# A change to a kernel

A Trainium2 kernel in raw Bass for eight cores. Each change is traced through the code before it is run; then its result is given, and at the end why.

## The inputs

From the reference program:

~~~python
D_MODEL = 1024
BATCH = 8
SEQ = 2048
DEPTH = 2
DEC_BATCH = 128
DEC_SEQ = 4
PAST_LEN = 16384
D_PLE = 256
EPS = 1e-6
A_GROUPS = 4
D_A = D_MODEL // 2
A_CH = D_A // A_GROUPS
CHUNK = 128
D_B = D_MODEL // 2
CONV_W = 3
C_GROUPS = 4
D_C = D_MODEL // 2
C_CH = D_C // C_GROUPS
POOL_WINDOWS = (2, 4, 8, 16)
MAX_WIN = 16
N_BRANCH = 3
SPLITS = (D_A, 2 * D_A, 2 * D_A + D_B, 2 * D_A + 2 * D_B, 2 * D_A + 3 * D_B, 2 * D_A + 3 * D_B + D_C)
D_IN_TOTAL = 2 * D_A + 3 * D_B + D_C + N_BRANCH * D_MODEL
D_FF = 2816
def setup_inputs(seed: int = 0) -> dict:
    key = jax.random.key(seed)
    ks = iter(jax.random.split(key, 48))
    def nrm(shape, scale):
        return jax.random.normal(next(ks), shape, jnp.float32) * scale
    def gain(shape):
        return 1.0 + nrm(shape, 0.05)
    L = DEPTH
    return {
        'x_prompt': nrm((BATCH, SEQ, D_MODEL), 1.0),
        'x_sample': nrm((DEC_BATCH, DEC_SEQ, D_MODEL), 1.0),
        'state_conv': nrm((L, DEC_BATCH, CONV_W - 1, D_B), 1.0),
        'state_pool': nrm((L, DEC_BATCH, MAX_WIN - 1, D_C), 1.0),
        'p_prompt': nrm((L, BATCH, SEQ, D_PLE), 1.0),
        'p_sample': nrm((L, DEC_BATCH, DEC_SEQ, D_PLE), 1.0),
        'g_ffn1': gain((L, D_MODEL)),
        'w_ffn1_up': nrm((L, D_MODEL, 2 * D_FF), D_MODEL ** -0.5),
        'w_ffn1_down': nrm((L, D_FF, D_MODEL), D_FF ** -0.5),
        'g_mix': gain((L, D_MODEL)),
        'w_in': nrm((L, D_MODEL, D_IN_TOTAL), D_MODEL ** -0.5),
        'a_ln_g': gain((L, D_A)),
        'a_ln_b': nrm((L, D_A), 0.02),
        'a_ws': nrm((L, A_GROUPS, CHUNK, CHUNK), 0.5 * CHUNK ** -0.5),
        'a_bs': 1.0 + nrm((L, A_GROUPS, CHUNK), 0.1),
        'a_out': nrm((L, D_A, D_MODEL), D_A ** -0.5),
        'b_conv': nrm((L, CONV_W, D_B), CONV_W ** -0.5),
        'b_out': nrm((L, D_B, D_MODEL), D_B ** -0.5),
        'c_w': nrm((L, C_GROUPS, C_CH, C_CH), C_CH ** -0.5),
        'c_scale': 1.0 + nrm((L, D_C), 0.1),
        'c_out': nrm((L, D_C, D_MODEL), D_C ** -0.5),
        'w_o': nrm((L, D_MODEL, D_MODEL), D_MODEL ** -0.5),
        'g_ffn2': gain((L, D_MODEL)),
        'w_ffn2_up': nrm((L, D_MODEL, 2 * D_FF), D_MODEL ** -0.5),
        'w_ffn2_down': nrm((L, D_FF, D_MODEL), D_FF ** -0.5),
        'g_ple': gain((L, D_MODEL)),
        'w_ple_gate': nrm((L, D_MODEL, D_MODEL), D_MODEL ** -0.5),
        'w_ple_proj': nrm((L, D_PLE, D_MODEL), D_PLE ** -0.5),
        'g_final': gain((D_MODEL,)),
    }
~~~

## The kernel

This version passes the check below. Parts that the changes do not touch are left out, as marked.

~~~python
import numpy as np
from contextlib import ExitStack
import concourse.bass as bass
import concourse.mybir as mybir
from concourse.bass_utils import run_bass_kernel_spmd
F32 = mybir.dt.float32
BF16 = mybir.dt.bfloat16
AF = mybir.ActivationFunctionType
ALU = mybir.AluOpType
L = 2
D = 1024
DFF = 2816
NF = DFF // 128
DIN = 6144
EPS = 1e-6
NSLOT = 4
SLOT_EL = 3072
NV = 48
TT = 1088
WARM_FFN, WARM_MIX, WARM_PLE, WARM_NSTAT, WARM_XLD = 50, 70, 60, 30, 15
HEAD = 2
STAT_LAG = 8
G_FFN1, G_MIX, G_FFN2, G_PLE, C_SCALE, B_CONV = 0, 8, 16, 24, 32, 36
MERGED = [16, 17, 18, 19, 20, 21, 0, 1]
GROUPS = [[(0, 512), (512, 512)], [(0, 384), (384, 384), (768, 320)]]
CGROUPS = [[(0, 512, "p"), (512, 512, "p")], [(0, 512, "p"), (512, 512, "p"), (1024, 64, "s")]]
NBLK = [8, 9]
def meeting(c0, n, groups):
    return [i for i, g in enumerate(groups) if g[0] < c0 + n and c0 < g[0] + g[1]]
def block(i):
    return i * 128, (64 if i == 8 else 128)
class Tally:
    def __init__(self):
        self.sems, self.value, self.after, self.make = {}, {}, {}, None
    def restart(self):
        self.value = {}
    def sem(self, name):
        if name not in self.sems:
            self.sems[name] = self.make(name)
        return self.sems[name]
    def tick(self, name, *key, by=1):
        self.value[name] = self.value.get(name, 0) + by
        self.after[name, key] = self.value[name]
        return self.sem(name), by
    def land(self, name, *key):
        return self.tick(name, *key, by=16)
    def done(self, name, *key):
        return self.sem(name), self.after.get((name, key), 1)
class Ring:
    def __init__(self):
        self.turn, self.held, self.at = 0, {}, {}
    def take(self, among, key, freed_by):
        i = among[self.turn % len(among)]
        self.turn += 1
        self.at[key] = (i, self.held.get(i))
        self.held[i] = freed_by
    def peek(self, among):
        i = among[self.turn % len(among)]
        return i, self.held.get(i)
class CountingWalk:
    def matmul(self, *a, **k):
        return self
    transpose = activation = tensor_tensor = tensor_scalar = scalar_tensor_tensor = matmul
    tensor_copy = memset = affine_select = dma_start = wait_ge = then_inc = matmul
class Waits:
    def __init__(self, e):
        self.e, self.seen = e, {}
    def wait_ge(self, sem, n):
        if self.seen.get(sem.num, 0) < n:
            self.seen[sem.num] = n
            self.e.wait_ge(sem, n)
def build_nc():
    nc = bass.Bass("TRN2", target_bir_lowering=False)
    def din(name, shape):
        return nc.dram_tensor(name, list(shape), F32, kind="ExternalInput").ap()
    def dout(name, shape):
        return nc.dram_tensor(name, list(shape), F32, kind="ExternalOutput").ap()
    xp = din("xp", [2048, D]); xs = din("xs", [64, D])
    sconv = din("sconv", [L, 32, 512]); spool = din("spool", [L, 240, 512])
# ... lines 80 to 94 left out
    T = Tally()
    tick, land, done = T.tick, T.land, T.done
    banks_ring, ringA, ringB, ringP = Ring(), Ring(), Ring(), Ring()
    bank_at, tmpA_at, tmpB_at, pooled_at = banks_ring.at, ringA.at, ringB.at, ringP.at
    slabs, slot_of, place_of = {}, {}, []
    def plan_slabs(t, l):
        def ffn(w):
            for f in range(NF):
                slabs["up", t, l, w, f] = [(w_up[w][l, :, f * 128:(f + 1) * 128], 8, 128),
                                           (w_up[w][l, :, DFF + f * 128:DFF + (f + 1) * 128], 8, 128)]
            for d in range(8):
                slabs["down", t, l, w, d] = [(w_dn[w][l, :, d * 128:(d + 1) * 128], NF, 128)]
        ffn(0)
        for s in range(2):
            slabs["u", t, l, s] = [(w_in[l, :, s * 256:(s + 1) * 256], 8, 256)]
        for s in range(2):
            slabs["v", t, l, s] = [(w_in[l, :, 512 + s * 256:512 + (s + 1) * 256], 8, 256)]
        for j in range(4):
            slabs["conv", t, l, j] = [(w_in[l, :, o + j * 128:o + (j + 1) * 128], 8, 128) for o in (1536, 2048, 1024)]
        for s in range(2):
            slabs["xc", t, l, s] = [(w_in[l, :, 2560 + s * 256:2560 + (s + 1) * 256], 8, 256)]
        for dp in range(4):
            slabs["out", t, l, dp] = [(o[l, :, dp * 256:(dp + 1) * 256], 4, 256) for o in (a_out, b_out, c_out)]
            for d in (2 * dp, 2 * dp + 1):
                slabs["gate", t, l, d] = [(w_in[l, :, 3072 + br * 1024 + d * 128:3072 + br * 1024 + (d + 1) * 128], 8, 128)
                                          for br in range(3)]
        for s in range(4):
            slabs["wo", t, l, s] = [(w_o[l, :, s * 256:(s + 1) * 256], 8, 256)]
        ffn(1)
        for hf in range(2):
            slabs["pp", t, l, hf] = [(w_pp[l, :, hf * 512:(hf + 1) * 512], 2, 512)]
            for s in (2 * hf, 2 * hf + 1):
                slabs["pg", t, l, s] = [(w_pg[l, :, s * 256:(s + 1) * 256], 8, 256)]
    for t in range(2):
        for l in range(L):
            plan_slabs(t, l)
    slab_order = list(slabs)
    steps = []
    stage_turn = [0]
    stage_hold = [("ws_cast",), ("bd_cast",)]
    def free_slab(key, event):
        if len(place_of) < len(slab_order):
            nxt = slab_order[len(place_of)]
            place_of.append(nxt)
            slot_of[nxt] = slot_of[key]
            steps.append(("load", nxt, event))
    def schedule():
        add = steps.append
        lag = []
        add(("setup",))
        for s in range(NSLOT):
            k = slab_order[s]
            place_of.append(k)
            slot_of[k] = s
            add(("load", k, None))
        for t in range(2):
            G, C = GROUPS[t], CGROUPS[t]
            ng = len(G)
            rot = list(range(8 - ng))
            def bank(key, freed_by, rot=rot):
                banks_ring.take(rot, key, freed_by)
            def warm(n, rot=rot):
                add(("warm", n) + banks_ring.peek(rot))
            def after_x(n, d, g, t=t):
                add(("sq", t, n, d, g))
                lag.append(("stat", t, n, d, g))
                if len(lag) > STAT_LAG:
                    add(lag.pop(0))
            def flush():
                while lag:
                    add(lag.pop(0))
            def norm(n, t=t, ng=ng):
                for g in range(ng):
                    if n == 0:
                        add(("sq0", t, g))
                        warm(WARM_NSTAT)
                        add(("stat0", t, g))
                    add(("rstd", t, n, g))
                    add(("apply", t, n, g))
            def ffn(l, w, t=t, ng=ng):
                n = 4 * l + 2 * w
                norm(n)
                warm(WARM_FFN)
                def up(f, g):
                    k = (t, l, w, f, g)
                    bank(("up_g",) + k, ("silu",) + k)
                    bank(("up_u",) + k, ("act",) + k)
                    ringA.take([0, 1], ("silu",) + k, ("act",) + k)
                    add(("up",) + k)
                for g in range(ng):
                    for f in range(HEAD):
                        up(f, g)
                for f in range(HEAD):
                    free_slab(("up", t, l, w, f), ("up_u", t, l, w, HEAD - 1, ng - 1))
                for f in range(HEAD, NF):
                    for g in range(ng):
                        up(f, g)
                    free_slab(("up", t, l, w, f), ("up_u", t, l, w, f, ng - 1))
                p_left = list(range(NBLK[t])) if w == 0 else []
                def pload():
                    i = p_left.pop(0)
                    bank(("ptr", t, l, i), ("pcopy", t, l, i))
                    add(("pload", t, l, i))
                for d in range(8):
                    for g in range(ng):
                        k = (t, l, w, d, g)
                        bank(("down",) + k, ("res",) + k)
                        add(("down",) + k)
                        after_x(n + 1, d, g)
                    free_slab(("down", t, l, w, d), ("down", t, l, w, d, ng - 1))
                    if p_left:
                        pload()
                while p_left:
                    pload()
                flush()
            def mixer(l, t=t, ng=ng):
                norm(4 * l + 1)
                warm(WARM_MIX)
                if t == 1:
                    for k in range(3):
                        bank(("sttr", l, k), ("stcopy", l, k))
                    add(("state", l, stage_hold[0], stage_hold[1]))
                    stage_hold[0], stage_hold[1] = ("sttr", l, 1), ("sttr", l, 2)
                for g in range(ng):
                    for j in range(4):
                        bank(("u", t, l, j, g), ("ugelu", t, l, j, g))
                        add(("u", t, l, j, g))
                for s in range(2):
                    free_slab(("u", t, l, s), ("u", t, l, 3, ng - 1))
                for i in range(NBLK[t]):
                    bank(("v", t, l, i), ("vgelu", t, l, i))
                    ringA.take([0, 1], ("vsq", t, l, i), ("vsq", t, l, i))
                    add(("v", t, l, i))
                for s in range(2):
                    free_slab(("v", t, l, s), ("v", t, l, NBLK[t] - 1))
                add(("vstats", t, l))
                v_left = list(range(NBLK[t]))
                for j in range(4):
                    add(("convh", t, l, j))
                    for c in range(len(C)):
                        k = (t, l, j, c)
                        bank(("cg",) + k, ("ccopy",) + k)
                        bank(("xb",) + k, ("cin",) + k)
                        bank(("bg",) + k, ("ybin",) + k)
                        ringA.take([0, 1], ("ccopy",) + k, ("cin",) + k)
                        ringB.take([0, 1], ("tap",) + k, ("ybin",) + k)
                        add(("conv",) + k)
                        if v_left:
                            add(("vn", t, l, v_left.pop(0)))
                    add(("convs", t, l, j))
                    free_slab(("conv", t, l, j), ("bg", t, l, j, len(C) - 1))
                while v_left:
                    add(("vn", t, l, v_left.pop(0)))
                pc_lag = []
                def pc():
                    k = pc_lag.pop(0)
                    bank(("pc",) + k, ("pcs",) + k)
                    add(("pc",) + k)
                for j in range(4):
                    add(("xch", t, l, j))
                    for c in range(len(C)):
                        k = (t, l, j, c)
                        bank(("xc",) + k, ("xccopy",) + k)
                        ringP.take([0, 1, 2, 3], ("pfin",) + k, ("pc",) + k)
                        add(("xc",) + k)
                        pc_lag.append(k)
                        if len(pc_lag) > 3:
                            pc()
                    add(("xcs", t, l, j))
                    if j % 2:
                        free_slab(("xc", t, l, j // 2), ("xc", t, l, j, len(C) - 1))
                while pc_lag:
                    pc()
                if t == 1:
                    for what in ("trc", "trp"):
                        bank((what, l, 0), (what + "_copy", l))
                        bank((what, l, 1), (what + "_copy", l))
                        add((what, l, stage_hold[1]))
                        stage_hold[1] = (what + "_out", l)
                for c in range(len(C)):
                    for j in range(4):
                        k = (t, l, j, c)
                        bank(("sg",) + k, ("sgb",) + k)
                        ringB.take([0, 1], ("sgb",) + k, ("sgmul",) + k)
                        add(("sgate",) + k)
                for dp in range(4):
                    for d in (2 * dp, 2 * dp + 1):
                        for g in range(ng):
                            ringB.take([0, 1], ("acc", t, l, d, g), ("mg", t, l, d, g, 2))
                            for br in range(3):
                                k = (t, l, d, g, br)
                                bank(("gate",) + k, ("gsig",) + k)
                                bank(("ybr",) + k, ("mgm",) + k)
                                ringA.take([0, 1], ("gsig",) + k, ("mg" if br else "mgm",) + k)
                                add(("merge",) + k)
                        free_slab(("gate", t, l, d), ("ybr", t, l, d, ng - 1, 2))
                    free_slab(("out", t, l, dp), ("ybr", t, l, 2 * dp + 1, ng - 1, 2))
                for d in range(8):
                    for g in range(ng):
                        bank(("wo", t, l, d, g), ("wores", t, l, d, g))
                        add(("wo", t, l, d, g))
                        after_x(4 * l + 2, d, g)
                    if d % 2:
                        free_slab(("wo", t, l, d // 2), ("wo", t, l, d, ng - 1))
                flush()
            def ple(l, t=t, ng=ng):
                norm(4 * l + 3)
                warm(WARM_PLE)
                for s in range(4):
                    for g in range(ng):
                        for d in (2 * s, 2 * s + 1):
                            k = (t, l, d, g)
                            bank(("pg",) + k, ("psig",) + k)
                            bank(("pp",) + k, ("pmul",) + k)
                            ringA.take([0, 1], ("psig",) + k, ("pmul",) + k)
                            ringB.take([0, 1], ("pmul",) + k, ("padd",) + k)
                            add(("ple",) + k)
                            after_x(4 * l + 4, d, g)
                    free_slab(("pg", t, l, s), ("pp", t, l, 2 * s + 1, ng - 1))
                    if s % 2:
                        free_slab(("pp", t, l, s // 2), ("pp", t, l, 2 * s + 1, ng - 1))
                flush()
            for i in range(NBLK[t]):
                si = stage_turn[0] % 2
                stage_turn[0] += 1
                warm(WARM_XLD)
                bank(("xtr", t, i, 0), ("xcpa", t, i))
                bank(("xtr", t, i, 1), ("xcpd", t, i))
                add(("xload", t, i, si, stage_hold[si]))
                stage_hold[si] = ("xtr", t, i, 1)
            for l in range(L):
                ffn(l, 0)
                mixer(l)
                ffn(l, 1)
                ple(l)
            norm(8)
            warm(WARM_FFN)
            for i in range(NBLK[t]):
                si = stage_turn[0] % 2
                stage_turn[0] += 1
                bank(("ytr", t, i, 0), ("ycpa", t, i))
                bank(("ytr", t, i, 1), ("ycpd", t, i))
                add(("ystore", t, i, si, stage_hold[si]))
                stage_hold[si] = (f"yout{si}", t, i)
    schedule()
    assert len(place_of) == len(slab_order)
    with ExitStack() as es:
        def sb(name, shape, dt=F32):
            return es.enter_context(nc.sbuf_tensor("sb_" + name, list(shape), dt))
        xT = sb("xT", [128, 8, TT])
        hT = sb("hT", [128, 8, TT], BF16)
        R = sb("R", [128, 22, TT], BF16)
        vbf = sb("vbf", [128, 9, 512], BF16)
        pT = sb("pT", [128, 2, TT], BF16)
        slots = [sb(f"slot{i}", [128, SLOT_EL], BF16) for i in range(NSLOT)]
        stage = [sb(f"stage{i}", [128, D]) for i in range(2)]
        pstage = [sb(f"pstage{i}", [128, 256]) for i in range(2)]
        tmpA = [sb(f"tmpA{i}", [128, 512]) for i in range(2)]
        tmpB = [sb(f"tmpB{i}", [128, 512]) for i in range(2)]
        msb = sb("ms", [128, 512])
        rstd = sb("rstd", [128, 512])
        cinp = sb("cinp", [128, 2 + 1024])
        cins = sb("cins", [128, 4, 96])
        xcb = sb("xcb", [128, 15 + 1024])
        xcs = sb("xcs", [128, 4, 304])
        lev = [sb(f"lev{i}", [128, 15 + 512]) for i in range(2)]
        pooled = [sb(f"pooled{i}", [128, 512], BF16) for i in range(4)]
        hist_c = sb("hist_c", [128, L, 4, 2])
        hist_p = sb("hist_p", [128, L, 4, 15])
        vs_f = sb("vs_f", [64, 512])
        vstat = sb("vstat", [128, 9, 8])
        vg_s = sb("vg_s", [64, 512])
        vtmp = sb("vtmp", [128, 512])
        ident = sb("ident", [128, 128]); mask = sb("mask", [128, 128])
        ones_bf = sb("ones_bf", [128, 128], BF16)
        scr = sb("scr", [128, 1]); epsb = sb("epsb", [128, 1])
        invcnt = sb("invcnt", [128, 4, 16])
        vec_sb = sb("vec_sb", [128, L * NV + 8])
        wsT_b = sb("wsT_b", [128, L * 4, 128], BF16)
        bd_b = sb("bd_b", [64, L * 4, 64], BF16)
        cw_b = sb("cw_b", [128, L, 4, 128], BF16)
        bias4 = sb("bias4", [128, L, 4 * 128]); biass = sb("biass", [128, L, 4 * 64])
        lng = sb("lng", [128, L, 512]); lnb = sb("lnb", [128, L, 512])
        banks = [es.enter_context(nc.psum_tensor(f"bank{i}", [128, 512], F32)) for i in range(8)]
        T.make = lambda name: es.enter_context(nc.semaphore("s_" + name))
        ones_f = tmpB[0][:, 0:128]
        wsT_f = stage[0][:, :].rearrange("p (g t) -> p g t", t=128)
        bd_f = stage[1][0:64, 0:512].rearrange("p (g t) -> p g t", t=64)
        def slab_views(key):
            out, off = [], 0
            for _, kc, c in slabs[key]:
                out.append(slots[slot_of[key]][:, off:off + kc * c].rearrange("p (k c) -> p k c", c=c))
                off += kc * c
            assert off <= SLOT_EL
            return out
        def slab_in(key):
            return done(f"slab{slot_of[key]}", key)
        def vcol(l, off, c):
            o = l * NV + off + c
            return vec_sb[:, o:o + 1]
        def gain_col(n, c):
            if n == 8:
                return vec_sb[:, L * NV + c:L * NV + c + 1]
            return vcol(n // 4, (G_FFN1, G_MIX, G_FFN2, G_PLE)[n % 4], c)
        def cols(t, g):
            c0, n = GROUPS[t][g]
            return c0, n, slice(c0, c0 + n)
        def stat_bank(g):
            return banks[7 - g]
        def xsrc(t, i):
            return (xs, 64) if i == 8 else (xp[t * 1024 + i * 128:t * 1024 + (i + 1) * 128, :], 128)
        def tensor_program(e):
            w = Waits(e)
            def take(*key):
                b, freed = bank_at[key]
                if freed:
                    w.wait_ge(*done(*freed))
                return banks[b]
            def chain(out, pairs):
                last = None
                for i, (lt, rh) in enumerate(pairs):
                    last = e.matmul(out, lt, rh, start=(i == 0), stop=(i == len(pairs) - 1))
                return last
            for st in steps:
                kind, k = st[0], st[1:]
                if kind == "warm":
                    n, b, freed = k
                    w.wait_ge(*done("consts"))
                    if freed:
                        w.wait_ge(*done(*freed))
                    for _ in range(n):
                        e.matmul(banks[b][:, 0:128], ones_bf[:], ones_bf[:], start=True, stop=True)
                elif kind == "xload":
                    t, i, si, _ = k
                    _, m = block(i)
                    w.wait_ge(*done("ident"))
                    w.wait_ge(*done(f"xin{si}", t, i))
                    for hh in range(2):
                        b = take("xtr", t, i, hh)
                        for c in range(4):
                            last = e.transpose(b[:, c * 128:c * 128 + m], stage[si][:m, (4 * hh + c) * 128:(4 * hh + c + 1) * 128], ident[:m, :m])
                        last.then_inc(*tick("xtr", t, i, hh))
                elif kind == "stat0":
                    t, g = k
                    c0, n, cs = cols(t, g)
                    w.wait_ge(*done("sq0", t, g))
                    chain(stat_bank(g)[:, :n], [(ones_bf[:], hT[:, c, cs]) for c in range(8)]).then_inc(*tick("stat", t, 0, g))
                elif kind == "stat":
                    t, nn, d, g = k
                    c0, n, cs = cols(t, g)
                    w.wait_ge(*done("sq", t, nn, d, g))
                    src = R if nn % 4 == 0 else hT
                    last = e.matmul(stat_bank(g)[:, :n], ones_bf[:], src[:, d, cs], start=(d == 0), stop=(d == 7))
                    if d == 7:
                        last.then_inc(*tick("stat", t, nn, g))
                elif kind == "up":
                    t, l, wh, f, g = k
                    c0, n, cs = cols(t, g)
                    wg, wu = slab_views(("up", t, l, wh, f))
                    w.wait_ge(*slab_in(("up", t, l, wh, f)))
                    w.wait_ge(*done("apply", t, 4 * l + 2 * wh, g))
                    b = take("up_g", *k)
                    chain(b[:, :n], [(wg[:, kk, :], hT[:, kk, cs]) for kk in range(8)]).then_inc(*tick("up_g", *k))
                    b = take("up_u", *k)
                    chain(b[:, :n], [(wu[:, kk, :], hT[:, kk, cs]) for kk in range(8)]).then_inc(*tick("up_u", *k))
                elif kind == "down":
                    t, l, wh, d, g = k
                    c0, n, cs = cols(t, g)
                    wd, = slab_views(("down", t, l, wh, d))
                    w.wait_ge(*slab_in(("down", t, l, wh, d)))
                    w.wait_ge(*done("act", t, l, wh, NF - 1, g))
                    b = take("down", *k)
                    chain(b[:, :n], [(wd[:, kk, :], R[:, kk, cs]) for kk in range(NF)]).then_inc(*tick("down", *k))
                elif kind == "pload":
                    t, l, i = k
                    _, m = block(i)
                    w.wait_ge(*done(f"pin{i % 2}", t, l, i))
                    b = take("ptr", *k)
                    for kk in range(2):
                        last = e.transpose(b[:, kk * 128:kk * 128 + m], pstage[i % 2][:m, kk * 128:(kk + 1) * 128], ident[:m, :m])
                    last.then_inc(*tick("ptr", *k))
                elif kind == "state":
                    l = k[0]
                    w.wait_ge(*done("state", l, 2))
                    for q, (si, c_lo, m) in enumerate(((0, 0, 32), (0, 512, 120), (1, 0, 120))):
                        b = take("sttr", l, q)
                        for j in range(4):
                            last = e.transpose(b[:, j * 128:j * 128 + m], stage[si][:m, c_lo + j * 128:c_lo + (j + 1) * 128], ident[:m, :m])
                        last.then_inc(*tick("sttr", l, q))
                elif kind == "u":
                    t, l, j, g = k
                    c0, n, cs = cols(t, g)
                    wu, = slab_views(("u", t, l, j // 2))
                    w.wait_ge(*slab_in(("u", t, l, j // 2)))
                    w.wait_ge(*done("apply", t, 4 * l + 1, g))
                    b = take("u", *k)
                    o = (j % 2) * 128
                    chain(b[:, :n], [(wu[:, kk, o:o + 128], hT[:, kk, cs]) for kk in range(8)]).then_inc(*tick("u", *k))
                elif kind == "v":
                    t, l, i = k
                    t0, m = block(i)
                    b = take("v", *k)
                    for g in meeting(t0, m, GROUPS[t]):
                        w.wait_ge(*done("apply", t, 4 * l + 1, g))
                    for s in range(2):
# ... lines 500 to 520 left out
                elif kind == "pc":
# ... lines 522 to 525 left out
                    b = take("pc", *k)
                    e.matmul(b[:, :n], cw_b[:, l, j, :], pooled[pooled_at["pfin", t, l, j, c][0]][:, :n], start=True, stop=True).then_inc(*tick("pc", *k))
                elif kind in ("trc", "trp"):
                    l = k[0]
# ... lines 530 to 541 left out
                elif kind == "sgate":
# ... lines 543 to 546 left out
                    if c < 2:
                        for i in range(n // 128):
                            tb = c0 // 128 + i
                            w.wait_ge(*done("vn3", t, l, tb))
                            last = e.matmul(b[:, i * 128:(i + 1) * 128], vbf[:, tb, j * 128:(j + 1) * 128], wsT_b[:, l * 4 + j, :], start=True, stop=True)
                    else:
                        w.wait_ge(*done("vn3", t, l, 8))
                        last = e.matmul(b[:, :64], vbf[:64, 8, j * 128:(j + 1) * 128], bd_b[:, l * 4 + j, :], start=True, stop=True)
                    last.then_inc(*tick("sg", *k))
                elif kind == "merge":
# ... lines 557 to 603 left out
        def scalar_program(e):
            w = Waits(e)
            for st in steps:
                kind, k = st[0], st[1:]
                if kind == "xload":
                    t, i = k[:2]
                    t0, m = block(i)
                    w.wait_ge(*done("xtr", t, i, 0))
                    src = banks[bank_at["xtr", t, i, 0][0]][:, :].rearrange("p (c t) -> p c t", t=128)[:, :, :m]
                    e.activation(out=xT[:, 0:4, t0:t0 + m], in_=src, func=AF.Copy).then_inc(*tick("xcpa", t, i))
                elif kind == "sq0":
# ... lines 615 to 633 left out
                elif kind == "rstd":
                    t, nn, g = k
                    c0, n, cs = cols(t, g)
                    if g == 0 and nn:
                        w.wait_ge(*done("consts"))
                        e.activation(out=scr[:, 0:1], in_=epsb[:, 0:1], func=AF.Ln)
                    w.wait_ge(*done("consts"))
                    w.wait_ge(*done("stat", t, nn, g))
                    if g:
# ... lines 643 to 651 left out
                elif kind == "up":
# ... lines 653 to 656 left out
                    if freed:
                        w.wait_ge(*done(*freed))
                    e.activation(out=tmpA[ti][:, :n], in_=banks[bank_at[("up_g",) + k][0]][:, :n], func=AF.Silu).then_inc(*tick("silu", *k))
                elif kind == "pload":
                    t, l, i = k
                    t0, m = block(i)
                    w.wait_ge(*done("ptr", *k))
                    src = banks[bank_at[("ptr",) + k][0]][:, 0:256].rearrange("p (k c) -> p k c", c=128)[:, :, :m]
                    e.activation(out=pT[:, :, t0:t0 + m], in_=src, func=AF.Copy).then_inc(*tick("pcopy", *k))
                elif kind == "state":
                    l = k[0]
                    for q, (m, dst) in enumerate(((32, cins[:, :, 0:32]), (120, xcs[:, :, 0:120]), (120, xcs[:, :, 120:240]))):
                        w.wait_ge(*done("sttr", l, q))
                        src = banks[bank_at["sttr", l, q][0]][:, :].rearrange("p (j c) -> p j c", c=128)[:, :, :m]
                        e.activation(out=dst, in_=src, func=AF.Copy).then_inc(*tick("stcopy", l, q))
                elif kind == "u":
                    t, l, j, g = k
                    c0, n, cs = cols(t, g)
                    w.wait_ge(*done("u", *k))
                    e.activation(out=R[:, j, cs], in_=banks[bank_at[("u",) + k][0]][:, :n], func=AF.Gelu_apprx_tanh).then_inc(*tick("ugelu", *k))
                elif kind == "v":
                    t, l, i = k
                    t0, m = block(i)
                    dst = vg_s[:m, :] if i == 8 else vbf[:m, i, :]
                    w.wait_ge(*done("v", *k))
                    e.activation(out=dst, in_=banks[bank_at[("v",) + k][0]][:m, :], func=AF.Gelu_apprx_tanh,
                                 accum_out=vstat[:m, i, 0:1]).then_inc(*tick("vgelu", *k))
                    w.wait_ge(*done("vgelu", *k))
# ... lines 685 to 704 left out
                elif kind == "conv":
# ... lines 706 to 709 left out
                    if freed:
                        w.wait_ge(*done(*freed))
                    e.activation(out=tmpA[ti][:, :n], in_=banks[bank_at[("cg",) + k][0]][:, :n], func=AF.Copy).then_inc(*tick("ccopy", *k))
                elif kind == "xc":
                    t, l, j, c = k
                    c0, n, what = CGROUPS[t][c]
                    w.wait_ge(*done("xc", *k))
                    src = banks[bank_at[("xc",) + k][0]]
                    if what == "p":
                        if j or l or t:
# ... lines 720 to 724 left out
                elif kind == "pc":
# ... lines 726 to 728 left out
                    w.wait_ge(*done("const", "vec"))
                    e.activation(out=R[:, 12 + j, c0:c0 + n], in_=banks[bank_at[("pc",) + k][0]][:, :n], func=AF.Copy,
                                 scale=vcol(l, C_SCALE, j)).then_inc(*tick("pcs", *k))
                elif kind in ("trc", "trp"):
# ... lines 733 to 735 left out
                    m0, m1 = (2, 32) if kind == "trc" else (15, 64)
                    e.activation(out=stage[1][0:m0, 0:512], in_=banks[bank_at[kind, l, 0][0]][0:m0, :], func=AF.Copy)
                    e.activation(out=stage[1][0:m1, 512:1024], in_=banks[bank_at[kind, l, 1][0]][0:m1, :], func=AF.Copy).then_inc(*tick(kind + "_copy", l))
                elif kind == "merge":
                    t, l, d, g, br = k
# ... lines 741 to 743 left out
                    if freed:
                        w.wait_ge(*done(*freed))
                    e.activation(out=tmpA[ti][:, :n], in_=banks[bank_at[("gate",) + k][0]][:, :n], func=AF.Sigmoid).then_inc(*tick("gsig", *k))
                elif kind == "ple":
                    n = cols(k[0], k[3])[1]
                    w.wait_ge(*done("pg", *k))
                    ti, freed = tmpA_at[("psig",) + k]
                    if freed:
                        w.wait_ge(*done(*freed))
                    e.activation(out=tmpA[ti][:, :n], in_=banks[bank_at[("pg",) + k][0]][:, :n], func=AF.Sigmoid).then_inc(*tick("psig", *k))
                elif kind == "ystore":
                    t, i, si, freed = k
                    _, m = block(i)
                    w.wait_ge(*done("ytr", t, i, 0))
                    w.wait_ge(*done(*freed))
                    e.activation(out=stage[si][:m, 0:512], in_=banks[bank_at["ytr", t, i, 0][0]][:m, :], func=AF.Copy).then_inc(*tick("ycpa", t, i))
        def vector_program(e):
            w = Waits(e)
            taps_before = pool_before = None
            def tmpB_for(*key):
                i, freed = tmpB_at[key]
                if freed:
                    w.wait_ge(*done(*freed))
                return tmpB[i]
            for st in steps:
                kind, k = st[0], st[1:]
                if kind == "setup":
# ... lines 771 to 777 left out
                    e.tensor_copy(out=bd_b[:], in_=bd_f).then_inc(*tick("bd_cast"))
                elif kind == "xload":
                    t, i = k[:2]
                    t0, m = block(i)
                    w.wait_ge(*done("xtr", t, i, 1))
                    src = banks[bank_at["xtr", t, i, 1][0]][:, :].rearrange("p (c t) -> p c t", t=128)[:, :, :m]
                    e.tensor_copy(out=xT[:, 4:8, t0:t0 + m], in_=src).then_inc(*tick("xcpd", t, i))
                elif kind == "apply":
# ... lines 786 to 792 left out
                elif kind == "up":
# ... lines 794 to 796 left out
                    w.wait_ge(*done("up_u", *k))
                    e.tensor_tensor(out=R[:, f, cs], in0=tmpA[tmpA_at[("silu",) + k][0]][:, :n], in1=banks[bank_at[("up_u",) + k][0]][:, :n],
                                    op=ALU.mult).then_inc(*tick("act", *k))
                elif kind == "down":
                    t, l, wh, d, g = k
                    c0, n, cs = cols(t, g)
                    w.wait_ge(*done("down", *k))
                    e.scalar_tensor_tensor(out=xT[:, d, cs], in0=banks[bank_at[("down",) + k][0]][:, :n], scalar=0.5, in1=xT[:, d, cs],
                                           op0=ALU.mult, op1=ALU.add).then_inc(*tick("res", *k))
                elif kind == "vstats":
                    t, l = k
                    w.wait_ge(*done("consts"))
                    w.wait_ge(*done("vsq", t, l, NBLK[t] - 1))
                    e.tensor_scalar(out=vstat[:, :, 2], in0=vstat[:, :, 0], scalar1=1.0 / 512.0, scalar2=None, op0=ALU.mult).then_inc(*tick("vmean", *k))
# ... lines 811 to 828 left out
                elif kind == "conv":
# ... lines 830 to 840 left out
                    w.wait_ge(*done("xb", *k))
                    e.tensor_tensor(out=buf[:, o:o + n], in0=tmpA[tmpA_at[("ccopy",) + k][0]][:, :n], in1=banks[bank_at[("xb",) + k][0]][:, :n],
                                    op=ALU.mult).then_inc(*tick("cin", *k))
                    w.wait_ge(*done("cin", *k))
# ... lines 845 to 853 left out
                    w.wait_ge(*done("bg", *k))
                    e.tensor_tensor(out=R[:, 8 + j, c0:c0 + n], in0=tb[:, :n], in1=banks[bank_at[("bg",) + k][0]][:, :n], op=ALU.mult).then_inc(*tick("ybin", *k))
                elif kind == "convs":
                    t, l, j = k
                    w.wait_ge(*done("consts"))
                    w.wait_ge(*done("cin", t, l, j, 1))
                    e.tensor_copy(out=hist_c[:, l, j, :], in_=cinp[:, 1024:1026]).then_inc(*tick("convs", *k))
# ... lines 861 to 870 left out
                elif kind == "xc":
# ... lines 872 to 896 left out
                    if t == 0 and c == 0:
                        tb = lev[(j + 1) % 2]
                        e.scalar_tensor_tensor(out=pooled[pi][:, 16:n], in0=cur[:, o + 16:o + n], scalar=1.0 / win, in1=xin[:, o + 16:o + n],
                                               op0=ALU.mult, op1=ALU.subtract)
                        w.wait_ge(*done("consts"))
                        e.tensor_tensor(out=tb[:, 0:16], in0=cur[:, o:o + 16], in1=invcnt[:, j, :], op=ALU.mult).then_inc(*tick("pfix", *k))
                        w.wait_ge(*done("pfix", *k))
# ... lines 904 to 911 left out
                elif kind == "sgate":
                    t, l, j, c = k
                    c0, n, _ = CGROUPS[t][c]
                    tb = tmpB_for("sgb", *k)
                    b = banks[bank_at[("sg",) + k][0]]
                    w.wait_ge(*done("sg", *k))
                    w.wait_ge(*done("const", "all"))
# ... lines 919 to 928 left out
                elif kind == "merge":
# ... lines 930 to 932 left out
                    ta = tmpA[tmpA_at[("gsig",) + k][0]]
                    y = banks[bank_at[("ybr",) + k][0]]
                    w.wait_ge(*done("gsig", *k))
                    w.wait_ge(*done("ybr", *k))
# ... lines 937 to 945 left out
                elif kind == "wo":
                    t, l, d, g = k
                    c0, n, cs = cols(t, g)
                    w.wait_ge(*done("wo", *k))
                    e.tensor_tensor(out=xT[:, d, cs], in0=xT[:, d, cs], in1=banks[bank_at[("wo",) + k][0]][:, :n], op=ALU.add).then_inc(*tick("wores", *k))
                elif kind == "ple":
                    t, l, d, g = k
# ... lines 953 to 955 left out
                    w.wait_ge(*done("pp", *k))
                    e.tensor_tensor(out=tb[:, :n], in0=tmpA[tmpA_at[("psig",) + k][0]][:, :n], in1=banks[bank_at[("pp",) + k][0]][:, :n],
                                    op=ALU.mult).then_inc(*tick("pmul", *k))
                    w.wait_ge(*done("pmul", *k))
                    e.tensor_tensor(out=xT[:, d, cs], in0=xT[:, d, cs], in1=tb[:, :n], op=ALU.add).then_inc(*tick("padd", *k))
                elif kind == "ystore":
# ... lines 962 to 964 left out
                    w.wait_ge(*done(*freed))
                    e.tensor_copy(out=stage[si][:m, 512:1024], in_=banks[bank_at["ytr", t, i, 1][0]][:m, :]).then_inc(*tick("ycpd", t, i))
        def gpsimd_program(e):
            w = Waits(e)
            for st in steps:
                kind, k = st[0], st[1:]
                if kind == "setup":
# ... lines 972 to 975 left out
                    e.affine_select(out=mask[:], in_=ones_f, pattern=[[1, 128]], compare_op=ALU.is_ge, fill=0.0, base=0,
                                    channel_multiplier=-1).then_inc(*tick("mask"))
                    e.memset(ones_bf[:], 1.0 / 1024.0)
                    e.memset(epsb[:], EPS)
                    for j in range(4):
# ... lines 981 to 984 left out
                    e.memset(vstat[:], 1.0)
                    e.memset(hist_c[:], 0.0).then_inc(*tick("consts"))
                    e.dma_start(out=cw_b[:], in_=c_w.rearrange("l g c d -> c l g d")).then_inc(*land("cw"))
                elif kind == "load":
# ... lines 989 to 1008 left out
        def sync_program(e):
            w = Waits(e)
            for st in steps:
                kind, k = st[0], st[1:]
                if kind == "setup":
# ... lines 1014 to 1021 left out
                    T.after["const", ("vec",)] = T.after["const", ("all",)]
                elif kind == "xload":
                    t, i, si, freed = k
                    src, m = xsrc(t, i)
# ... lines 1026 to 1119 left out
_NC_CACHE = {}
# ... lines 1121 to 1138 left out
~~~

## The check

Each version is built for the chip and then run in the instruction-level simulator with its race detector on. The run must end, and the outputs must be finite and agree with the reference within bounds. A version can fail by a data race, a semaphore race, a deadlock, NaN or inf, wrong values, a read of memory that it has not written, or a refusal by the build. The simulator fills memory that was never written with NaN and refuses most reads of bytes that still belong to an earlier tile.

## Change 1, to the kernel above

~~~diff
--- before.py
+++ after.py
@@ -17,7 +17,6 @@
 SLOT_EL = 3072
 NV = 48
 TT = 1088
-WARM_FFN, WARM_MIX, WARM_PLE, WARM_NSTAT, WARM_XLD = 50, 70, 60, 30, 15
 HEAD = 2
 STAT_LAG = 8
 G_FFN1, G_MIX, G_FFN2, G_PLE, C_SCALE, B_CONV = 0, 8, 16, 24, 32, 36
@@ -153,8 +152,6 @@
             rot = list(range(8 - ng))
             def bank(key, freed_by, rot=rot):
                 banks_ring.take(rot, key, freed_by)
-            def warm(n, rot=rot):
-                add(("warm", n) + banks_ring.peek(rot))
             def after_x(n, d, g, t=t):
                 add(("sq", t, n, d, g))
                 lag.append(("stat", t, n, d, g))
@@ -167,14 +164,12 @@
                 for g in range(ng):
                     if n == 0:
                         add(("sq0", t, g))
-                        warm(WARM_NSTAT)
                         add(("stat0", t, g))
                     add(("rstd", t, n, g))
                     add(("apply", t, n, g))
             def ffn(l, w, t=t, ng=ng):
                 n = 4 * l + 2 * w
                 norm(n)
-                warm(WARM_FFN)
                 def up(f, g):
                     k = (t, l, w, f, g)
                     bank(("up_g",) + k, ("silu",) + k)
@@ -209,7 +204,6 @@
                 flush()
             def mixer(l, t=t, ng=ng):
                 norm(4 * l + 1)
-                warm(WARM_MIX)
                 if t == 1:
                     for k in range(3):
                         bank(("sttr", l, k), ("stcopy", l, k))
@@ -299,7 +293,6 @@
                 flush()
             def ple(l, t=t, ng=ng):
                 norm(4 * l + 3)
-                warm(WARM_PLE)
                 for s in range(4):
                     for g in range(ng):
                         for d in (2 * s, 2 * s + 1):
@@ -317,7 +310,6 @@
             for i in range(NBLK[t]):
                 si = stage_turn[0] % 2
                 stage_turn[0] += 1
-                warm(WARM_XLD)
                 bank(("xtr", t, i, 0), ("xcpa", t, i))
                 bank(("xtr", t, i, 1), ("xcpd", t, i))
                 add(("xload", t, i, si, stage_hold[si]))
@@ -328,7 +320,6 @@
                 ffn(l, 1)
                 ple(l)
             norm(8)
-            warm(WARM_FFN)
             for i in range(NBLK[t]):
                 si = stage_turn[0] % 2
                 stage_turn[0] += 1
@@ -417,14 +408,7 @@
                 return last
             for st in steps:
                 kind, k = st[0], st[1:]
-                if kind == "warm":
-                    n, b, freed = k
-                    w.wait_ge(*done("consts"))
-                    if freed:
-                        w.wait_ge(*done(*freed))
-                    for _ in range(n):
-                        e.matmul(banks[b][:, 0:128], ones_bf[:], ones_bf[:], start=True, stop=True)
-                elif kind == "xload":
+                if kind == "xload":
                     t, i, si, _ = k
                     _, m = block(i)
                     w.wait_ge(*done("ident"))
~~~

### Trace

1. The diff, hunk by hunk.
 - Header: the five `WARM_*` constants go.
 - `warm()` helper: goes. It appended `("warm", n)` plus `banks_ring.peek(rot)`. `peek` does not advance `turn` and does not set `held`.
 - `norm`: `warm(WARM_NSTAT)` between `sq0` and `stat0` goes.
 - `ffn`, `mixer`, `ple`, the x-load loop, and the point after `norm(8)`: one `warm` call each goes.
 - `tensor_program`: the `"warm"` branch goes, with its waits on `consts` and on `freed`, and its matmuls reading `ones_bf` and writing `banks[b][:, 0:128]`. `xload` becomes the first branch.

2. Leftover names. Is any removed name still used? The printed code has no other `warm(` and no other `WARM_`. `Ring.peek` stays, with no caller printed. No other program has a printed `"warm"` branch, and an unmatched kind was skipped anyway. The step list still starts with `("setup",)`, four loads, then `xload`. Nothing breaks in the Python.

3. Ring numbering. Could removal move banks? `peek` returns `among[self.turn % len(among)]` and changes nothing. For t=0, `rot` is 0..5. Block 0 takes banks 0 and 1, block 1 takes 2 and 3, block 2 takes 4 and 5, block 3 takes 0 and 1 with freed `("xcpa", 0, 0)` and `("xcpd", 0, 0)`. These are the same with and without `warm`. Every `take` keeps its bank and its freed event.

4. The removed `freed` waits. Did a later writer depend on one?
 - x-load: `warm` peeked the bank that the next `bank(("xtr", t, i, 0), …)` takes. `take("xtr", …)` waits for the same event itself.
 - `ffn`: the next take is `up_g` on the peeked bank. `mixer`: `u`, or `sttr` for t=1. `ple`: `pg`. After `norm(8)`: `ytr`. Each take keeps its own wait in the printed branches for `up_g`, `sttr`, `u`, and it is the same `bank_at` record.
 - `WARM_NSTAT`: the peeked bank lies in `rot`, while `stat0` writes `stat_bank(g) = banks[7 - g]`, outside it.
 These waits close on `if freed: w.wait_ge(*done(*freed))` in `take`.

5. Stat banks for t=1, middle of the run. GROUPS[1] has three groups, so `stat_bank(2)` is bank 5, which was in t=0's ring. Did a warm protect it? For t=1 `rot` is 0..4, so no warm peeked bank 5. Its protection comes through the x loads: block 0 and block 1 of t=1 carry `stage_hold[si]` equal to the `yout` events of t=0, and those stores can only follow both evacuations of their blocks; the sync lines that make them wait are left out. Removal does not alter this.

6. The removed `consts` wait. Who writes `ones_bf`, and what does `consts` cover? On GpSimd, in order: the left out lines 972 to 975, then `e.affine_select(out=mask[:] …).then_inc(*tick("mask"))`, then `e.memset(ones_bf[:], 1.0 / 1024.0)` with no increment of its own, `e.memset(epsb[:], EPS)`, the `invcnt` loop, `e.memset(vstat[:], 1.0)`, and `e.memset(hist_c[:], 0.0).then_inc(*tick("consts"))`. So `consts` goes from 0 to 1 once, and it is the first printed semaphore event after the write of `ones_bf`.

7. Who reads `ones_bf` on the TensorEngine now? `stat0`: `w.wait_ge(*done("sq0", t, g))` followed by `chain(stat_bank(g)[:, :n], [(ones_bf[:], hT[:, c, cs]) for c in range(8)])`. Later `stat` reads it too, after waiting only on `sq`. Before the change the very first tensor step was a warm for block 0, which waited `consts >= 1`. That covered every later read of `ones_bf` on that engine. In the printed tensor branches there is now no wait on `consts` at all.

8. Does another wait in front of the first `stat0` order it? First trips for t=0: `xload` blocks 0 to 7 wait `ident`, `xin0` or `xin1`, and from block 3 on `xcpa` and `xcpd`. Then `sq0` (0, 0), then `stat0` (0, 0).
 - `ident`: its producer is not printed. The printed part after `mask` holds no `tick("ident")`, so if it is on GpSimd it stands before the `ones_bf` memset and does not cover it.
 - `xin`: its loads for blocks 0 and 1 are held by `ws_cast` and `bd_cast`. `bd_cast` is a vector copy of `bd_f`; the vector setup lines are partly left out. Nothing printed there ties it to `consts`; `mask`, the obvious operand there, is produced before the memset.
 - `xcpa`: scalar waits `xtr` only. `xcpd`: vector waits `xtr` only.
 None of these printed waits carries the memset.

9. Could `sq0` carry it? Its scalar body (lines 615 to 633) is left out. It produces the squares of `xT` into `hT`, which need none of the GpSimd constants. A hint: in `rstd`, for nn = 0 and g = 0, the code waits `consts` itself, `w.wait_ge(*done("consts"))`, before using the constants. `pfix`, `vstats` and `convs` do likewise: each consumer asks for `consts` where it needs it. That style makes a hidden `consts` wait inside `sq0` unlikely but not excluded. The unseen lines leave this open.

10. Does the slab path help? GpSimd issues `load` DMAs after setup, but `slab_in` is first waited on by `up`, which follows `stat0` and `apply`. Scalar's `rstd` wait on `consts` precedes `apply` and so covers work from there on, not the first `stat0` of group 0.

11. Does timing rescue it? The memsets are small and the x loads pay a DMA fixed cost near two microseconds each, so the values are probably in place in time and the numbers would be right. That is not an order: the Trainium skill's architecture page says the engines run in parallel and synchronize only through semaphores. A race detector looks for the ordering edge, and on the printed lines the GpSimd write of `ones_bf` and the PE read in `stat0` (0, 0) have none.

12. Other effects. The PE clock would run colder, which affects speed only. The warm matmuls wrote columns 0 to 127 of a bank with `start=True`, and each later chain also opens with `start=(i == 0)`, so accumulation does not change. No wait becomes unreachable, since warms incremented nothing; deadlock closes there.

13. Weighing. All bank waits survive in `take`. The lost one is `consts` in front of the weight operand `ones_bf`. The forecast is a data race between the memset on GpSimd and the first `stat0` matmul, met at t=0, g=0. The remaining doubt is the left out scalar body of `sq0` and the vector setup, either of which could carry `consts`.

Verdict before the run: it fails with a data race (chance of passing: 27 in 100).

### Result

The version failed with a data race.

~~~text
RaceCondition: Single-core race (core 0)
READ(sb_ones_bf) without proper synchronization with prior op WRITE(sb_ones_bf) which is Pool instruction #8, but this READ is only synchronized with Pool instructions through #7.
Prior Instruction I-30315 :  PL Memset out=[dt.bfloat16@sb_ones_bf_set:[[128, 128], [1, 128]]] mode=Const constant=14976 
Current Instruction I-130 :  PE Matmult out=[dt.float32@bank7_set:[[512, 128], [1, 512]]] in=[dt.bfloat16@sb_hT_set:[[8704, 128], [1, 512]], dt.bfloat16@sb_ones_bf_set:[[128, 128], [1, 128]]] start_tensor_calc=True stop_tensor_calc=False tile_size=(128, 128) tile_position=(0, 0) 
~~~

## Trying a fix

Steps 6 to 8 of the trace found this fault. Pool instruction #8, the Memset of `sb_ones_bf` (I-30315), is not ordered before PE matmul I-130, which writes `bank7`, that is `stat_bank(0)` in `stat0` (0, 0). The PE had synchronized with Pool only through #7.

~~~diff
--- before.py
+++ after.py
@@ -422,4 +422,5 @@
                     t, g = k
                     c0, n, cs = cols(t, g)
+                    w.wait_ge(*done("consts"))
                     w.wait_ge(*done("sq0", t, g))
                     chain(stat_bank(g)[:, :n], [(ones_bf[:], hT[:, c, cs]) for c in range(8)]).then_inc(*tick("stat", t, 0, g))
~~~

`consts` is raised after the `ones_bf` memset, and the PE now waits for it before its first `stat0`; that wait stays in force for every later `stat`. The Pool setup waits for nothing the PE produces at that point, as the removed warm waited even earlier, so no deadlock is expected. The bank waits remain in `take`. The remaining risk is another read in left-out PE lines that leaned on an earlier warm wait. Chance of passing: 92 in 100.

The patched version passed the check.

The run confirms that the patch cures the fault and that no second fault or deadlock was hidden behind it in the simulator; the patched version was not run on a chip. The wait also covers the setup memsets between that of `ones_bf` and the increment of `consts`, as the removed one did, and `Waits` issues it once. All warm-up matmuls stay removed, so nothing of the change is given up. The printed lines show no other place to mend. The left-out reads that the forecast worried about raised no report.

## Why change 1 failed

The rule that decides the case comes from the detector's message: a read is ordered only up to the last instruction of the other engine that a wait covers. The Trainium skill's architecture page agrees that engines run in parallel and synchronize only through semaphores.

Before the change, the warm ahead of block 0 gave the TensorEngine its `consts` wait. In the changed version nothing on a chip orders the memset before the matmul, so a late memset would give wrong statistics; the x loads probably hide it in practice (not run).

The trace in hindsight. The trace reached the real cause. Steps 6 to 8 decided it and hold. Steps 8 and 9 left a doubt over left-out lines: the producer of `ident`, the vector setup and the scalar body of `sq0`. The failing run settles it, because the order reached only as far as the instruction before the memset, so none of them carried it. The patched version passed with one wait on `consts` added, which bears the cause out. Step 11's timing estimate was not tested.

To carry over. When warm-up matmuls are removed from one engine's stream, list the waits they held and check whether the next reader of each constant, here `ones_bf`, is still ordered after its write, by its own wait, an earlier one on its engine or a chain of waits through other engines.
